# A change to a kernel

A Trainium2 kernel in Tile. Each change is traced through the code before it is run; then its result is given, and at the end why.

## The inputs

From the reference program:

~~~python
D_MODEL = 1024
BATCH = 1
SEQ = 1024
DEPTH = 1
CTX_LEN = 256
GRID_W = 64
RET_HEADS = 4
RET_DK = 128
RET_DV = 128
RET_QK = RET_HEADS * RET_DK
RET_V = RET_HEADS * RET_DV
DIFF_HEADS = 4
DIFF_HD = 64
DIFF_DV = 2 * DIFF_HD
DIFF_QK = DIFF_HEADS * 2 * DIFF_HD
DIFF_V = DIFF_HEADS * DIFF_DV
MIX_WIDTH = RET_V + DIFF_V
IN_COLS = 2 * RET_QK + 2 * RET_V + 2 * DIFF_QK + DIFF_V
D_FF = 2816
CONV_WIDTH = 3
CHUNK = 128
Q_BLOCK = 128
ROPE_BASE = 10000.0
EPS = 1e-6
GN_EPS = 1e-5
N_MOD = 6
kernel_name = "hybrid_retention_diffattn_dit_layer"
_drawn_inputs = setup_inputs
def setup_inputs(seed: int = 0) -> dict:
    key = jax.random.key(seed)
    ks = jax.random.split(key, 20)
    f32 = jnp.float32
    D = D_MODEL
    a = 5.0 + jnp.arange(RET_HEADS, dtype=f32)
    base_logit = jnp.log(2.0 ** a - 1.0)
    return {
        "x": jax.random.normal(ks[0], (BATCH, SEQ, D), f32),
        "c": jax.random.normal(ks[1], (BATCH, D), f32),
        "ctx": jax.random.normal(ks[2], (BATCH, CTX_LEN, D), f32),
        "c_ctx": jax.random.normal(ks[3], (D,), f32),
        "w_mod": jax.random.normal(ks[4], (DEPTH, D, N_MOD * D), f32) * (0.5 * D ** -0.5),
        "b_mod": jax.random.normal(ks[5], (DEPTH, N_MOD * D), f32) * 0.02,
        "norm1_g": 1.0 + 0.02 * jax.random.normal(ks[6], (DEPTH, D), f32),
        "w_in": jax.random.normal(ks[7], (DEPTH, D, IN_COLS), f32) * D ** -0.5,
        "ret_decay_logit": base_logit[None, None, :] + 0.1 * jax.random.normal(ks[8], (DEPTH, 2, RET_HEADS), f32),
        "ret_gn_g": 1.0 + 0.02 * jax.random.normal(ks[9], (DEPTH, 2, RET_V), f32),
        "diff_lambda": 0.1 * jax.random.normal(ks[10], (DEPTH, 4, DIFF_HD), f32),
        "diff_subln_g": 1.0 + 0.02 * jax.random.normal(ks[11], (DEPTH, DIFF_V), f32),
        "w_out": jax.random.normal(ks[12], (DEPTH, MIX_WIDTH, D), f32) * MIX_WIDTH ** -0.5,
        "norm2_g": 1.0 + 0.02 * jax.random.normal(ks[13], (DEPTH, D), f32),
        "w_up": jax.random.normal(ks[14], (DEPTH, D, 2 * D_FF), f32) * D ** -0.5,
        "conv_w": jax.random.normal(ks[15], (DEPTH, CONV_WIDTH, 2 * D_FF), f32) * CONV_WIDTH ** -0.5,
        "conv_b": 0.02 * jax.random.normal(ks[16], (DEPTH, 2 * D_FF), f32),
        "w_down": jax.random.normal(ks[17], (DEPTH, D_FF, D), f32) * D_FF ** -0.5,
        "final_g": 1.0 + 0.02 * jax.random.normal(ks[18], (D,), f32),
    }
def setup_inputs(seed=0):
    import zlib
    import numpy as np
    out = dict(_drawn_inputs(seed))
    spreads = {}
    factors = {'norm1_g': 6.214,
     'ret_gn_g': 8.0,
     'diff_lambda': 5.072,
     'diff_subln_g': 8.0,
     'norm2_g': 8.0,
     'conv_b': 8.0,
     'final_g': 2.903}
    for name, (base, spread) in spreads.items():
        noise = np.random.default_rng([zlib.crc32(name.encode()), seed]).standard_normal(out[name].shape)
        drawn = base * np.exp(spread * noise) if base else spread * noise
        out[name] = __import__('jax').numpy.asarray(drawn.astype(out[name].dtype))
    for name, factor in factors.items():
        out[name] = (out[name] * factor).astype(out[name].dtype)
    return out
~~~

## The kernel

This version passes the check below. Parts that the changes do not touch are left out, as marked.

~~~python
import itertools
from contextlib import ExitStack, nullcontext
import concourse.bass as bass
import concourse.tile as tile
from concourse import mybir
from concourse._compat import with_exitstack
F32 = mybir.dt.float32
F32R = mybir.dt.float32r
BF16 = mybir.dt.bfloat16
AF = mybir.ActivationFunctionType
ALU = mybir.AluOpType
AX = mybir.AxisListType
PSUM = bass.MemoryType.PSUM
DRAM = bass.MemoryType.DRAM
P = 128
D = 1024
KD = D // P
L = 1024
NT = L // P
LC = 256
NTC = LC // P
LK = LC + L
NKT = LK // P
H = 4
# ... lines 25 to 44 left out
K_K = K_M + 2 * P
NCONST = K_K + 2 * H
R_BMOD = 0
R_GN = 6144
R_FG = R_GN + 1024
R_DEC = R_FG + 1024
# ... lines 51 to 56 stand in the diff
OPS = dict(S="scores", M="least", E="exp", R="ratio", C="combine", T="turn", K="turned", V="values", O="out", Q="square", f="rstd", n="norm", Y="final", h="high", l="low")
TAU = dict(S0=0.6383, M0=1.1607, E0=1.3358, S1=0.0000, M1=0.2496, E1=0.5394, R=1.5264, C=1.9075, T0=2.7282, K0=2.9894, T1=2.0034, K1=2.3845, T2=2.5020, K2=2.8031, V0=3.2166, V1=3.3979, V2=3.4379, O=3.5960, Q=3.7453, f=4.1465, n=4.3243, Y=4.9985, h=5.1177, l=5.1770)
FORCE = (mybir.EngineType.PE, mybir.EngineType.DVE, mybir.EngineType.Activation, mybir.EngineType.SP)
def r32(ap):
    return ap.bitcast(F32)
@with_exitstack
def kernel_body(
# ... lines 64 to 74 left out
    w_out: bass.AP,
# ... lines 76 to 78 left out
):
# ... lines 80 to 82 left out
    edge = ctx.enter_context(tc.tile_pool(name="edge", bufs=1, side="right"))
    dr = ctx.enter_context(tc.tile_pool(name="dr", bufs=1, space=DRAM))
# ... lines 85 to 96 left out
    def rsqrt(out_ap, in_ap, mul, eps, n):
        nc.vector.tensor_scalar(out=out_ap, in0=in_ap, scalar1=mul, scalar2=eps, op0=ALU.mult, op1=ALU.add)
        return nc.gpsimd.tensor_tensor(out=out_ap, in0=out_ap, in1=mhalf[:, :n], op=ALU.pow).ins
    def in_order(start, engines=FORCE, end=None):
        last = {}
        for ins in nc.cur_bb.bb.instructions[start:end]:
            if ins.engine not in engines:
                continue
            if ins.engine in last:
                tc.add_manual_dep(ins, last[ins.engine].name, mybir.DependencyInfo(mybir.DependencyClass.NoSync, mybir.DependencyReason.DATA), reason="order")
            last[ins.engine] = ins
# ... lines 108 to 113 left out
    rqk_d = [dr.tile([P, NT, 4, P], F32, name=f"rqk{h}") for h in range(H)]
    kvg_d = [dr.tile([P, H, 4, 2, P], F32, name=f"kvg{g}") for g in range(NKT // 2)]
    ROW_KB, ROW_V, ROW_G, ROW_KF = 0, 1, 2, (3, 2)
    g1_d = dr.tile([P, D], F32, name="g1d")
    g2_d = dr.tile([P, D], F32, name="g2d")
    dq_d = [dr.tile([2, 64, 2, L], F32, name=f"dq{h}") for h in range(H)]
    dk_d = [dr.tile([2, 64, 2, LK], F32, name=f"dk{h}") for h in range(H)]
    dv_d = dr.tile([LK, 512], F32, name="dvd")
    x1_d = [dr.tile([P, D], F32, name=f"x1d{t}") for t in range(NT)]
    M = NF // 2
# ... lines 124 to 130 stand in the diff
    aload = ctx.enter_context(ExitStack())
    with ExitStack() as p1:
        pctx = p1.enter_context(ExitStack())
        late = p1.enter_context(ExitStack())
        wr = late.enter_context(tc.tile_pool(name="wr", bufs=2, side="right"))
        raws = ExitStack()
        xr = raws.enter_context(tc.tile_pool(name="xr", bufs=1, side="right"))
# ... lines 138 to 140 left out
        ps_a = psl.enter_context(tc.tile_pool(name="psa1", bufs=2, space=PSUM))
        pst = psx.enter_context(tc.tile_pool(name="pst1", bufs=3, space=PSUM))
        ps_b = psx.enter_context(tc.tile_pool(name="psb1", bufs=3, space=PSUM, side="right"))
        mm_tiles = [itertools.cycle([ps_a] * 2 + [ps_b] * 3)]
        def mm_tile(name):
            return next(mm_tiles[0]).tile([P, 512], F32, name=name, tag="mm")
# ... lines 147 to 158 left out
        def slice_load(src):
            n = next(n_slices)
            raw = raw_pools[n % len(raw_pools)]().tile([P, 2, 512], F32, name="raw")
            nc.sync.dma_start(out=raw, in_=src)
            pool = slice_pools[n % len(slice_pools)]()
            whi = pool.tile([P, 2, 512], F32R, name="whi")
            wlo = pool.tile([P, 2, 512], F32R, name="wlo")
            return raw, whi, wlo
        def split_slice(raw, whi, wlo):
            nc.scalar.copy(whi, raw)
            nc.vector.tensor_tensor(out=wlo, in0=raw, in1=r32(whi), op=ALU.subtract)
        def stream_parts(b):
            sl = []
            def load():
                kk = len(sl)
                sl.append(slice_load(w_in[b][:, 2 * kk : 2 * kk + 2, :]))
                return sl[-1]
# ... lines 176 to 178 left out
        def stream_block(b):
            get, load = stream_parts(b)
# ... lines 181 to 187 left out
        def load_rope(kind):
            rtab = rp.tile([P, 2, L], F32, name="rtab")
            nc.sync.dma_start(out=rtab, in_=rope[:, kind])
            return rtab
        def load_kvg(h, g, nm, r0, n, bufs=3):
# ... lines 193 to 211 left out
        class Step:
# ... lines 213 to 221 left out
            def first_state(self):
# ... lines 223 to 227 left out
                for c in range(NTC):
                    dst = rt.tile([P, P], F32, name="Sf")
# ... lines 230 to 249 left out
            def update(self, nxt):
                pu = pst.tile([P, P], F32, name="puf", tag="tr")
                mm(pu, self.kk, self.v, start=True, stop=True)
                nxt.S = rt.tile([P, P], F32, name="Sf")
                state_step(nxt.S, self.S, pu, self.h, 0)
# ... lines 255 to 281 left out
        def states_before():
# ... lines 283 to 285 left out
            def ask():
                if pairs:
                    waiting.append(load_kvg(*pairs.pop(0), "b", ROW_KB, 2, bufs=5))
# ... lines 289 to 291 left out
        def states_after(seq, waiting, ask):
            kv = ahead = prev = Sb = None
            for h, c in seq + [(None, None)]:
# ... lines 295 to 300 left out
                if cur is not None:
# ... lines 302 to 304 left out
                    if cc == 1:
                        prev = None
                        Sb = sb.tile([P, NT, P], F32, name="Sb") if hc < H - 1 else rt.tile([P, NT, P], F32, name="Sb", bufs=1)
                        Sbs.append(Sb)
                    dst = rt.tile([P, P], F32, name="S0", tag="Sf") if cc == 1 else Sb[:, NT - 1 if cc == 0 else cc - 3, :]
                    state_step(dst, prev, pu, hc, 1)
                    prev = dst
                if c is not None:
                    yield
        def context_keys(h):
            steps["ctx"] = load_kvg(h, 0, "c", ROW_V, 2, 1)
        def outputs():
            n_steps = H * NT
            for n in range(-2, n_steps + 4):
# ... lines 319 to 324 left out
                yield
                if 0 <= n < n_steps:
                    steps[n].output()
                yield
                if 0 <= n < n_steps and n % NT < NT - 1:
                    steps[n].update(steps[n + 1])
                if new and (n + 1) % NT == 0:
                    steps[n + 1].first_state()
                if 0 <= n + 2 < n_steps and (n + 2) % NT == 0:
                    context_keys((n + 2) // NT)
                if 0 <= n - 1 < n_steps:
# ... lines 336 to 350 stand in the diff
                for k in range(KD):
                    passes(pt, lhs(t, k), wget(k, 0, 512), k == 0, k == KD - 1)
                    tick()
                finish(t, pt)
        def store_to(dst, func=AF.Copy, scale=1.0, c0=0, center=False):
            def fin(t, pt):
                st = ev.tile([P, 4, P], F32, name="st", bufs=3)
                nc.scalar.activation(st.rearrange("p h e -> p (h e)"), pt, func, scale=scale)
                if center:
# ... lines 360 to 362 left out
                    nc.vector.tensor_tensor(out=st, in0=st, in1=mu.unsqueeze(2).to_broadcast([P, 4, P]), op=ALU.subtract)
                nc.sync.dma_start(out=dst(c0 + t), in_=st)
# ... lines 365 to 370 left out
        def decayed(xa, h, hf):
            o = er.tile([P, 4, 2, P], F32, name="xq", tag="xhl")
            for d in range(2):
                nc.gpsimd.tensor_tensor(out=o[:, :, d], in0=xa.rearrange("p (t l) -> p t l", l=P), in1=qd[:, h, d].unsqueeze(1).to_broadcast([P, 4, P]), op=ALU.mult)
            nc.sync.dma_start(out=rqk_d[h][:, 4 * hf : 4 * hf + 4, 2:4], in_=o)
        def split_store(src, dst):
            n = src.shape[-1]
            hl = er.tile([P, 2, 512], F32R, name="xhl")
            nc.scalar.copy(hl[:, 0, :n], src)
            nc.vector.tensor_tensor(out=hl[:, 1, :n], in0=src, in1=r32(hl[:, 0, :n]), op=ALU.subtract)
            newest["sp"] = nc.sync.dma_start(out=dst.rearrange("m p a l -> (m p) a l"), in_=r32(hl[:, :, :n])).ins
        def rotated(pt, dst, rtab, blk, scale, col0, h, hf):
            xa = er.tile([P, 512], F32, name="xa")
            xb = er.tile([P, 512], F32, name="xb")
            for q in range(P // blk):
                o = (q ^ 1) * blk
                nc.scalar.activation(xb[q * blk : (q + 1) * blk, :], pt[o : o + blk, :], AF.Copy, scale=scale)
            cs = rtab[:, 0, hf * 512 : (hf + 1) * 512]
            sn = rtab[:, 1, hf * 512 : (hf + 1) * 512]
            nc.vector.scalar_tensor_tensor(out=xa, in0=pt, scalar=scale, in1=cs, op0=ALU.mult, op1=ALU.mult)
# ... lines 391 to 407 left out
        def transposed(wget, dst, rtab, blk, scale, col0, order, nat=False, also=None):
            todo = []
            for h, hf in order:
# ... lines 411 to 416 left out
                xa = rotated(pt, dst, rtab, blk, scale, col0, h, hf)
# ... lines 418 to 455 left out
        def modulated2(i):
            acc = maccs.pop(i)
            if i in (0, 3):
                dst = g1_d if i == 0 else g2_d
# ... lines 460 to 478 left out
        with ExitStack() as p0:
            xp = p0.enter_context(tc.tile_pool(name="xp", bufs=1))
# ... lines 481 to 493 left out
            def row_sums(d):
                prs[d] = ps_b.tile([P, 512], F32, name="pr", tag="mm")
                raw = wts.pop(d)
# ... lines 497 to 536 left out
            wget, load = stream_parts(2)
# ... lines 538 to 546 left out
            def feature(d):
                raw = xraw[:, d, :]
# ... lines 549 to 566 left out
            def context_rows():
                raws.close()
                cp = pctx.enter_context(tc.tile_pool(name="cp", bufs=1, side="right", reuse_waits="tile"))
                cT.extend(cp.tile([P, KD, LC], F32R, name=f"cT{a}") for a in range(2))
# ... lines 571 to 581 left out
            raw, whi, wlo = load()
# ... lines 583 to 626 left out
            part = [pool.tile([P, 512], F32, name="pn", tag="mm") for pool in (ps_a, ps_a, ps_b, ps_b)]
            xc, halves2, n_pinned = [], second_half(), None
            squared = {1: (None, 4, 5), 2: (6, None, None), 3: (7, None, None)}
            for d in range(KD):
# ... lines 631 to 638 left out
                if d == 4:
                    n_pinned = len(nc.cur_bb.bb.instructions)
                    for t in range(NTC):
                        xc.append(xp.tile([P, D], F32, name=f"xc{t}"))
# ... lines 643 to 675 left out
        er = p1.enter_context(tc.tile_pool(name="er", bufs=2, reuse_waits="tile"))
        rp = p1.enter_context(tc.tile_pool(name="rp", bufs=1, reuse_waits="tile"))
        rc = late.enter_context(tc.tile_pool(name="rc", bufs=1, reuse_waits="tile"))
# ... lines 679 to 684 left out
        m2p = m2c.enter_context(tc.tile_pool(name="m2p", bufs=1, reuse_waits="tile"))
        raw_pools.append(lambda: m2p)
        slice_pools.append(lambda: m2p)
        rtab = load_rope(1)
# ... lines 689 to 701 left out
        with tc.tile_pool(name="rc0", bufs=1) as r0:
# ... lines 703 to 723 left out
            nc.scalar.activation(ez, ez, AF.Exp)
# ... lines 725 to 736 left out
            nc.scalar.activation(cd, lg, AF.Exp, scale=float(P))
            for h in range(H):
                for d in range(2):
                    l1 = lg[:, d * H + h : d * H + h + 1]
                    nc.scalar.activation(dec[:, h, d, :], dec[:, h, d, :], AF.Exp, scale=l1)
                    nc.vector.tensor_tensor(out=dec[:, h, d, :], in0=dec[:, h, d, :], in1=mk[:, d, :], op=ALU.mult)
                    nc.scalar.activation(qd[:, h, d, :], qd[:, h, d, :], AF.Exp, scale=l1)
                    nc.scalar.activation(kd[:, h, d : d + 1], kd[:, h, d : d + 1], AF.Exp, scale=l1)
        wg = stream_block(1)
        rtab = load_rope(0)
        natural(wg, ctx_lhs, range(NTC), context_decayed)
        transposed(wg, [q[:, :, 1] for q in rqk_d], rtab, 64, RET_SCALE, 0, by_head, True)
        wg = stream_block(0)
        transposed(wg, [q[:, :, 0] for q in rqk_d], rtab, 64, 1.0, 0, by_head, also=decayed)
        beside(iter(()), 0.0)
        raw_pools.pop()
        slice_pools.pop()
        pctx.close()
        m2c.close()
        rtx = p1.enter_context(ExitStack())
        sb = rtx.enter_context(tc.tile_pool(name="sb", bufs=H - 1, side="right", reuse_waits="tile"))
        rt = rtx.enter_context(tc.tile_pool(name="rt", bufs=2, side="right", reuse_waits="tile"))
# ... lines 759 to 768 stand in the diff
        mm_tiles[0] = itertools.cycle([ps_a])
        transposed(wg, dq_d, rtab, 32, -DIFF_SCALE, 0, by_head[-TAIL - 2 : -TAIL])
        beside(iter(()), 0.0)
        rtx.close()
        late.close()
        psx.close()
        def loads(name, bufs=1, **kw):
            return aload.enter_context(tc.tile_pool(name=name, bufs=bufs, side="right", reuse_waits="tile", **kw))
# ... lines 777 to 779 left out
        at0 = first_aT.enter_context(tc.tile_pool(name="at0", bufs=2, side="right", reuse_waits="tile"))
        pss = {m: loads(f"pss{m}", space=PSUM) for m in (1, 0)}
        n_units = NT * H
        units = {}
        class Unit:
            def __init__(self, i):
# ... lines 786 to 788 left out
                self.mt = al.tile([P, 2], F32, name="mt", bufs=3)
                self.s = al.tile([P, 2], F32, name="sa", bufs=5)
                self.pa, self.p, self.pt, self.aT = {}, {}, {}, None
            def scores(self, m):
                self.pa[m] = pss[m].tile([P, 1536], F32, name="pA")
                qs = slice(self.qt % 4 * P, (self.qt % 4 + 1) * P)
                for c0, c1 in ((0, 512), (512, 1024), (1024, LK)):
                    for i in range(2):
                        mm(self.pa[m][:, c0:c1], self.q[:, i, m, qs], self.k[:, m, c0:c1], start=(i == 0), stop=(i == 1))
            def least(self, m):
# ... lines 799 to 805 stand in the diff
                nc.vector.scalar_tensor_tensor(out=self.r, in0=self.r, scalar=self.s[:, 0:1], in1=nlam, op0=ALU.mult, op1=ALU.mult)
            def combine(self):
                nc.vector.scalar_tensor_tensor(out=self.p[0], in0=self.p[1], scalar=self.r, in1=self.p[0], op0=ALU.mult, op1=ALU.add)
            def turn(self, g):
                self.pt[g] = psa.tile([P, 4, P], F32, name="pt", tag="s", bufs=2)
                for i in range(min(4, NKT - 4 * g)):
                    nc.tensor.transpose(self.pt[g][:, i, :], self.p[0][:, (4 * g + i) * P : (4 * g + i + 1) * P], ident)
            def turned(self, g):
                if self.aT is None:
                    self.aT = (at if self.i > 1 else at0).tile([P, NKT, P], F32, name="aT")
                n = min(4, NKT - 4 * g)
                nc.scalar.copy(self.aT[:, 4 * g : 4 * g + n, :], self.pt[g][:, :n, :])
# ... lines 818 to 822 left out
            def out(self):
                self.o = at.tile([P, P], F32, name="oa")
                nc.scalar.copy(self.o, self.pv)
            def square(self):
                self.ss = at.tile([P, 1], F32, name="ssa")
                jk = at.tile([P, P], BF16, name="jka")
                nc.scalar.activation(jk, self.o, AF.Square, accum_out=self.ss)
                self.e = at.tile([P, 1], F32, name="e")
                nc.gpsimd.tensor_tensor(out=self.e, in0=self.s[:, 0:1], in1=self.s[:, 0:1], op=ALU.mult)
            def rstd(self):
                nc.vector.scalar_tensor_tensor(out=self.ss, in0=self.e, scalar=EPS * P, in1=self.ss, op0=ALU.mult, op1=ALU.add)
                self.pool_ins = nc.gpsimd.tensor_tensor(out=self.ss, in0=self.ss, in1=mhalf[:, :1], op=ALU.pow)
            def norm(self):
                nc.scalar.activation(self.o, self.o, AF.Copy, scale=self.ss)
            def final(self):
                self.y = yraw("y12" if self.qt < 4 else "y22", self.h)[:, self.qt % 4 * P : (self.qt % 4 + 1) * P]
                self.py = psa.tile([P, P], F32, name="pty", tag="s", bufs=2)
                nc.tensor.transpose(self.py, self.o, ident)
            def high(self):
                nc.scalar.activation(self.y, self.py, AF.Copy, scale=self.gain)
            def low(self):
                if self.qt == 3:
                    opb[self.h] = op_tile("b", self.h)
                    nc.scalar.copy(opb[self.h][:, 0, :], yraw("y12", self.h))
                    later.append(dict(out=opb[self.h][:, 1, :], in0=yraw("y12", self.h), in1=r32(opb[self.h][:, 0, :]), op=ALU.subtract))
                if self.qt == 7:
                    s2, y22, y12 = (yraw(n, self.h) for n in ("s2", "y22", "y12"))
# ... lines 850 to 855 left out
        def load(i):
            h, qt = divmod(i, NT)
            ms = ((1, 2), (0, 1)) if i == 0 else ((0, 2),)
            behind = iter(FIRST_LOADS if i == 0 else ())
            def spaced():
                n = next(behind, None)
                return nullcontext() if n is None else tc.issue_after(steps[n].pool_ins)
            if qt == 0:
                cur["k"] = ak[h % 2].tile([P, 2, LK], F32R, name="ks")
            if qt % 4 == 0:
                cur["q"] = (aq0, aq1)[qt // 4].tile([P, 2, 2, 4 * P], F32R, name="qhl")
            if qt % 4 == 0:
                for a in range(2):
                    with spaced():
                        nc.gpsimd.dma_start(out=cur["q"][a * 64 : (a + 1) * 64], in_=dq_d[h].rearrange("m p a l -> p a m l")[:, :, :, qt * P : (qt + 4) * P])
            if qt == 0:
                for m0, m1 in ms:
                    for a in range(2):
                        with spaced():
                            nc.gpsimd.dma_start(out=cur["k"][a * 64 : (a + 1) * 64, m0:m1], in_=dk_d[h].rearrange("m p a l -> p a m l")[:, a, m0:m1])
            if qt == 0:
                cur["v"] = av.tile([P, NKT, P], F32, name="va")
                nc.gpsimd.dma_start(out=cur["v"], in_=dv_d[:, h * P : (h + 1) * P].rearrange("(c p) e -> p c e", p=P))
            return dict(cur)
# ... lines 880 to 889 left out
        class LastQueries:
            def __init__(self, h, hf):
                self.h, self.hf = h, hf
                self.pt = ps_a.tile([P, 512], F32, name="pl", tag="mm")
                self.xa = er.tile([P, 512], F32, name="xa")
                self.xb = er.tile([P, 512], F32, name="xb")
# ... lines 896 to 909 left out
                self.hl = er.tile([P, 2, 512], F32R, name="xhl")
# ... lines 911 to 918 left out
            def rotated_on_gpsimd(self):
                for q in range(4):
                    nc.sync.dma_start(out=self.xb[q * 32 : (q + 1) * 32, :], in_=self.xa[(q ^ 1) * 32 : ((q ^ 1) + 1) * 32, :])
                self.hl = er.tile([P, 2, 512], F32R, name="xhl")
                done = []
                for o, a, b, op in (
                    (self.xa, self.xa, self.cs, ALU.mult),
                    (self.xb, self.xb, self.sn, ALU.mult),
                    (self.hl[:, 0, :], self.xa, self.xb, ALU.add),
                    (self.xa, self.xa, self.xb, ALU.add),
                    (self.hl[:, 1, :], self.xa, r32(self.hl[:, 0, :]), ALU.subtract),
                ):
                    done.append(nc.gpsimd.tensor_tensor(out=o, in0=a, in1=b, op=op).ins)
# ... lines 932 to 957 left out
        begin(2, "E1", "S0")
        in_order(start, FORCE[:3])
        last_sum = qb.rotated_on_gpsimd()
        qb.store()
        psl.close()
# ... lines 963 to 969 stand in the diff
        return [op_tile(tag, k, f"{name}{k}") for k in range(4)]
    PLACES = dict(s2=0, s3=2, y12=4, y22=6)
    raw_tiles = {}
    def yraw(n, k):
        key = n, k // 2
        if key not in raw_tiles:
# ... lines 976 to 1043 stand in the diff
        psa = p2.enter_context(tc.tile_pool(name="psa", bufs=1, space=PSUM, reuse_waits="tile"))
        start = len(nc.cur_bb.bb.instructions)
        order = sorted(TAU.items(), key=lambda it: it[1] % 1.0)
        for n in range(n_units + 8):
            if 2 < n < n_units:
                units[n] = Unit(n)
                vars(units[n]).update(fore[n])
            for op, t in order:
# ... lines 1052 to 1060 stand in the diff
                ak.append(loads("ak1"))
            if n + 3 < n_units:
                with tc.issue_after(units[n - 5].pool_ins.ins) if n >= 5 else nullcontext():
                    fore.append(load(n + 3))
        in_order(start)
        tc.add_manual_dep(last_sum, units[0].pool_ins.ins.name, mybir.DependencyInfo(mybir.DependencyClass.NoSync, mybir.DependencyReason.DATA), reason="order")
    while later:
        next_op()
    aload.close()
    wrS.close()
    ctx_r = ctx.enter_context(ExitStack())
    wst = ctx_r.enter_context(tc.tile_pool(name="wst", bufs=2, side="right"))
    wop = ctx_r.enter_context(tc.tile_pool(name="wop", bufs=6, side="right"))
    def split_op(src):
        hi = wop.tile([P, 4, P], F32R, name="whi")
        lo = wop.tile([P, 4, P], F32R, name="wlo")
        nc.scalar.copy(hi, src)
        nc.vector.tensor_tensor(out=lo, in0=src, in1=r32(hi), op=ALU.subtract)
        return hi, lo
    def raw_load(name, src, pool=None):
        o = (pool or wst).tile([P, KD, P], F32, name=name)
        nc.sync.dma_start(out=o, in_=src)
# ... lines 1083 to 1089 left out
    x1hp = rawp.enter_context(tc.tile_pool(name="x1h", bufs=1, side="right"))
    rwp = rawp.enter_context(tc.tile_pool(name="rwp", bufs=1, side="right"))
    x1lS = ExitStack()
    x1lp = x1lS.enter_context(tc.tile_pool(name="x1l", bufs=1, side="right"))
    xo = x1lS.enter_context(tc.tile_pool(name="xo", bufs=1, side="right"))
    x1 = [(x1lp if t < 4 else x1hp).tile([P, D], F32, name=f"x1_{t}") for t in range(NT)]
    raw0 = rwp.tile([P, KD, 512], F32, name="raw0")
# ... lines 1097 to 1106 left out
    def turned(hf, d, raw, on_act):
        pt = turn_tile[0]()
        for i in range(4):
            nc.tensor.transpose(pt[:, i * P : (i + 1) * P], x1[4 * hf + i][:, d * P : (d + 1) * P], ident)
        if on_act:
            nc.scalar.activation(raw, pt, AF.Identity, scale=m2[:, 1, d : d + 1], bias=m2[:, 0, d : d + 1])
        else:
            nc.vector.tensor_scalar(out=raw, in0=pt, scalar1=m2[:, 1, d : d + 1], scalar2=m2[:, 0, d : d + 1], op0=ALU.mult, op1=ALU.add)
    def split_to(src, tt, c):
        nc.scalar.copy(tt[c][:, 0, :], src)
        nc.vector.tensor_tensor(out=tt[c][:, 1, :], in0=src, in1=r32(tt[c][:, 0, :]), op=ALU.subtract)
    def turned0():
        for d in range(KD):
            turned(0, d, raw0[:, d, :], d % 2 == 0)
            split_to(raw0[:, d, :], (B11, B21)[d // 4], d % 4)
            yield
    NPRE = 3
    NSUM = 2
    def up_load(j):
        return raw_load("wra", w_up[j]), raw_load("wrb", w_up[j + NF], third_b if j == NSUM else None)
    def sums_in_place(a, b):
        a1, a2, b1, b2 = a[:, 0:4, :], a[:, 4:8, :], b[:, 0:4, :], b[:, 4:8, :]
        nc.gpsimd.tensor_tensor(out=b1, in0=b1, in1=b2, op=ALU.add)
        nc.gpsimd.tensor_tensor(out=a1, in0=b1, in1=a1, op=ALU.subtract)
        nc.gpsimd.tensor_tensor(out=a2, in0=a2, in1=a1, op=ALU.subtract)
    C = 512
    left, right = slice(0, C), slice(C, D)
    with ExitStack() as p3:
        psr = p3.enter_context(tc.tile_pool(name="psr", bufs=1, space=PSUM, side="right", reuse_waits="tile"))
        pso = p3.enter_context(tc.tile_pool(name="pso", bufs=1, space=PSUM, reuse_waits="tile"))
        def others(name):
            return [(psr if r < 2 else pso).tile([P, C], F32, name=f"{name}{r}", tag=f"o{r}") for r in range(4)]
        def out_product(ps, r, y, w, first):
            rs = slice(r * P, (r + 1) * P)
            for k in range(4):
                passes(ps, (y[k][:, 0, rs], y[k][:, 1, rs]), (w[k][:, 0, :], w[k][:, 1, :]), first and k == 0, k == 3, not first)
                tick()
        def to_x1(t, cols, ps):
            nc.vector.tensor_tensor(out=x1[t][:, cols], in0=ps, in1=x1[t][:, cols], op=ALU.add)
        def split_into(o, src):
            nc.scalar.copy(o[:, 0, :], src)
            nc.vector.tensor_tensor(out=o[:, 1, :], in0=src, in1=r32(o[:, 0, :]), op=ALU.subtract)
        def c_ops(n):
            o = [wst.tile([P, 2, C], F32R, name=n, tag=("wra", "wrb")[k % 2]) for k in range(4)]
            for k in range(4):
                split_into(o[k], yraw(n, k))
            return o
# ... lines 1154 to 1160 stand in the diff
            for k in range(4):
                split_into(o[k], srcs[k])
            return o
        for r in range(2):
            psr.tile([P, C], F32, name="spare", tag=f"o{r}")
        chain = [psr.tile([P, C], F32, name=f"oc{r}", tag=f"c{r}") for r in (3, 0, 1, 2)]
        chain = chain[1:] + chain[:1]
        for r in range(4):
            out_product(chain[r], r, a_ops, u_ops, True)
# ... lines 1170 to 1180 stand in the diff
            to_x1(r, left, other[r])
        t1o = split_all("v", "t1o", t1raw)
        s1o = split_all("a", "s1o", [yraw("s2", k) for k in range(4)])
# ... lines 1184 to 1200 stand in the diff
        t4o = split_all("v", "t4o", t4raw)
        B11 = [op_tile("r", k, f"B11{k}") for k in range(4)]
        B21 = [op_tile("r", 4 + k, f"B21{k}") for k in range(4)]
        turn_tile = [lambda c=itertools.cycle(range(2)): psr.tile([P, 512], F32, name="pt3", tag=f"o{next(c)}")]
        beside(turned0(), 0.5, -3.0)
        for r in range(4):
            out_product(chain[r], r, s3o, t3o, False)
# ... lines 1208 to 1210 left out
        raws = [up_load(j) for j in range(NSUM)]
        sums_in_place(*raws[0])
        for r in (3, 0, 1, 2):
            out_product(chain[r], r, y22o, t4o, False)
            to_x1(4 + r, left, chain[r])
            scaled = norm2(4 + r)
        with tc.issue_after(scaled):
            sums_in_place(*raws[1])
        beside(iter(()), 0.0)
    x1lS.close()
    ctx_t = ctx.enter_context(ExitStack())
    cmb = ctx_t.enter_context(tc.tile_pool(name="cmb", bufs=1, reuse_waits="tile"))
    psA = ctx_r.enter_context(tc.tile_pool(name="psA", bufs=4, space=PSUM, reuse_waits="tile"))
    psB = ctx_r.enter_context(tc.tile_pool(name="psB", bufs=2, space=PSUM, reuse_waits="tile"))
# ... lines 1225 to 1250 stand in the diff
            less(b21, b21, b11)
            split_to(b21, T4, c)
            yield
    def bank(name, pool=None):
        return (next(bank_cycle) if pool is None else pool).tile([P, 512], F32, name=name, tag="bank")
    def first_sum(chain, second):
        ua = cmb.tile([P, L], F32, name="ua", bufs=2)
        nc.scalar.copy(ua[:, :512], chain)
        nc.vector.tensor_tensor(out=ua[:, :512], in0=second, in1=ua[:, :512], op=ALU.add)
        return ua
    def combined(j):
        a, b = raws.pop(0)
        a1, a2, b1, b2 = a[:, 0:4, :], a[:, 4:8, :], b[:, 0:4, :], b[:, 4:8, :]
        if j < NSUM:
            s3 = cmb.tile([P, 4, P], F32, name="cmb", bufs=3)
            nc.gpsimd.tensor_tensor(out=s3, in0=b2, in1=a1, op=ALU.subtract)
            return dict(p3=a2, p4=b2, p5=b1, p6=a1, p7=s3)
        s1, s2, s3 = [cmb.tile([P, 4, P], F32, name="cmb", bufs=3) for _ in range(3)]
        nc.gpsimd.tensor_tensor(out=s1, in0=b1, in1=b2, op=ALU.add)
        nc.gpsimd.tensor_tensor(out=s2, in0=s1, in1=a1, op=ALU.subtract)
        nc.gpsimd.tensor_tensor(out=s3, in0=a1, in1=b1, op=ALU.subtract)
        nc.gpsimd.tensor_tensor(out=b1, in0=a2, in1=s2, op=ALU.subtract)
        return dict(p1=a1, p2=a2, p3=b1, p4=b2, p5=s1, p6=s2, p7=s3)
    chain, second, first, fifth, third = {}, {}, {}, {}, {}
    ops = [combined(j) for j in range(NSUM)]
# ... lines 1276 to 1282 stand in the diff
        second[j] = bank("second", psB)
        product(second[j], early[j][1], B21, True)
        if j < 2:
            split_ahead += [split_op(ops[i][("p5", "p3")[j]]) for i in range(NSUM)]
            first[j] = first_sum(chain[j], second[j])
    pstS.close()
    psC = ctx_r.enter_context(tc.tile_pool(name="psC", bufs=2, space=PSUM, side="right"))
    for j, pool in enumerate((psA, psC)):
        fifth[j] = bank("fifth", pool)
        product(fifth[j], split_ahead[j], T1, True)
    for j, pool in enumerate((psB, psC)):
        third[j] = bank("third", pool)
        product(third[j], split_ahead[NSUM + j], B22, True)
    beside(iter(()), 0.0)
# ... lines 1297 to 1299 left out
    with ExitStack() as p4:
        up = p4.enter_context(tc.tile_pool(name="up", bufs=2, side="right", reuse_waits="tile"))
        def conv_tap(i, idx):
            return cl[:, COL_CW + i * 44 + idx : COL_CW + i * 44 + idx + 1]
        def conv_middle(u, idx):
            t = up.tile([P, L], F32, name="tconv", bufs=4)
            nc.scalar.activation(t, u, AF.Identity, scale=conv_tap(1, idx), bias=cl[:, COL_CB + idx : COL_CB + idx + 1])
# ... lines 1307 to 1311 left out
        third_b = p4.enter_context(tc.tile_pool(name="third_b", bufs=1, side="right", reuse_waits="tile"))
        raws.append(up_load(NSUM))
# ... lines 1314 to 1331 left out
        class Block:
# ... lines 1333 to 1340 left out
            def split(self, *ps):
                for p in ps:
                    self.halves[p] = split_op(self.ops[p])
            def op(self, p):
                if p not in self.halves:
                    self.split(p)
                return self.halves.pop(p)
# ... lines 1348 to 1485 left out
        for m in range(2):
            pa = flat(raw_load("wra", a_d[0][m].rearrange("p c (a b) -> p (c a) b", b=P)))
# ... lines 1488 to 1500 left out
    with ExitStack() as p5:
        dop = p5.enter_context(tc.tile_pool(name="dop", bufs=2, side="right", reuse_waits="tile"))
        fin = p5.enter_context(tc.tile_pool(name="fin", bufs=1, side="right", reuse_waits="tile"))
        wres = p5.enter_context(tc.tile_pool(name="wres", bufs=1, reuse_waits="tile"))
        slots = itertools.cycle(("wra", "wrb"))
        def a_pair(i, m, n=2, alone=False):
            raw = raw_load(next(slots), a_d[i][m].rearrange("p c (a b) -> p (c a) b", b=P)) if n == 2 else wst.tile([P, KD, P], F32, name=next(slots))
            if n == 1:
                nc.sync.dma_start(out=raw[:, 0:4, :], in_=a_d[i][m][:, 0, :].rearrange("p (a b) -> p a b", b=P))
            raw = flat(raw)[:, : n * C]
# ... lines 1511 to 1516 left out
        def less(o, a, b):
            nc.vector.tensor_tensor(out=o, in0=a, in1=b, op=ALU.subtract)
# ... lines 1519 to 1522 left out
        W = {}
# ... lines 1524 to 1547 left out
        def add_to(pd, r, c):
            for t in range(4):
                dst = acc[4 * r + t][:, halves[c]]
# ... lines 1551 to 1555 left out
        def gated(t, c, src=None, xt=None):
            if xt is None:
                xt = x1_half(t, c)
            dst = acc[t][:, halves[c]]
            nc.vector.tensor_tensor(out=dst, in0=dst if src is None else src, in1=g2bc[:, halves[c]], op=ALU.mult)
            nc.vector.tensor_tensor(out=dst, in0=dst, in1=xt, op=ALU.add)
# ... lines 1562 to 1577 left out
        for m in range(M):
            s2, s1 = a_pair(1, m)
            t1 = split1(W[m, 0, 0])
# ... lines 1581 to 1592 left out
        for m in range(M):
            s3, s4 = a_pair(2, m)
# ... lines 1595 to 1611 left out
        def right_half(t, o):
            dst = acc[t][:, C:]
            nc.vector.tensor_tensor(out=dst, in0=o, in1=dst, op=ALU.add)
            squared(t, 1)
        def gained(r):
            dst = acc[r][:, C:]
# ... lines 1618 to 1716 left out
~~~

## The check

Each version is built for the chip and then run in the instruction-level simulator with its race detector on. The run must end, and the outputs must be finite and agree with the reference within bounds. A version can fail by a data race, a semaphore race, a deadlock, NaN or inf, wrong values, a read of memory that it has not written, or a refusal by the build. The simulator fills memory that was never written with NaN and refuses most reads of bytes that still belong to an earlier tile. Tile gives a tile its slot at its first write; tiles of one tag take their slots in the order in which the code first writes them, while other ready work may be reordered; a deadlock over slots is found when the kernel is built.

## Change 1, to the kernel above

~~~diff
--- before.py
+++ after.py
@@ -51,6 +51,7 @@
 R_LAM = R_DEC + 8
 TAIL = 2
 GAP = 128
+PREP_RATE, PREP_DUE = 0.4, -8.0
 SPARE = (16, 4)
 MOD_TICKS = 7
 FIRST_LOADS = (22, 23, 25, 26, 28, 30)
@@ -124,7 +125,8 @@
     a_d = [[dr.tile([P, 2, 512], F32, name=f"ad{i}_{m}") for m in range(M)] for i in range(3)]
     a_d.append([dr.tile([P, 2, 512], F32, name=f"ad3_{m}") for m in range((M + 1) // 2)])
     yr_d = [dr.tile([P, H, 2, 512], F32, name="yrd0"), dr.tile([P, H, 512], F32, name="yrd1")]
-    wt_d = {b: [dr.tile([P, 512], F32, name=f"wtd{b}{c}") for c in range(4)] for b in ("t1", "t2", "t3", "t4")}
+    wt_d = {b: [dr.tile([P, 512], F32, name=f"wtd{b}{c}") for c in range(4)] for b in ("w11", "t1", "t2", "t3", "t4")}
+    w2_d = [dr.tile([P, 2, 512], F32, name=f"w2d{c}") for c in range(4)]
     m2 = kp.tile([P, 2, KD], F32, name="m2")
     nlam = kp.tile([P, 1], F32, name="nlam")
     subg = kp.tile([P, H], F32, name="subg")
@@ -336,15 +338,53 @@
                     steps[n - 1].gate()
                 yield
         side = {"g": iter(()), "rate": 0.0, "due": 0.0}
+        along = {"g": iter(()), "rate": 0.0, "due": 0.0}
         def tick():
-            side["due"] += side["rate"]
-            while side["due"] >= 1.0:
-                side["due"] -= 1.0
-                next(side["g"], None)
+            for one in (side, along):
+                one["due"] += one["rate"]
+                while one["due"] >= 1.0:
+                    one["due"] -= 1.0
+                    next(one["g"], None)
         def beside(g, rate, due=0.0):
             for _ in side["g"]:
                 pass
             side.update(g=g, rate=rate, due=due)
+        def weight_blocks():
+            shared = rp.tile([P, 2, 2, 512], F32, name="g1", tag="rtab")
+            g1 = shared[:, 0]
+            nc.sync.dma_start(out=g1.rearrange("p n e -> p (n e)"), in_=g1_d)
+            blocks = {}
+            def load(c, i):
+                t = blocks[c, i] = shared[:, 1] if c % 2 > i else er.tile([P, 2, 512], F32, name=f"w{i}x", tag="xhl")
+                nc.sync.dma_start(out=t, in_=w_out[:, :, 4 * i + c, :].rearrange("n p e -> p n e"))
+            def gated(t, dst, src):
+                nc.gpsimd.tensor_tensor(out=t, in0=t, in1=g1, op=ALU.mult)
+                nc.gpsimd.dma_start(out=dst, in_=src)
+            def less(n, c, o, a, b):
+                nc.gpsimd.tensor_tensor(out=o, in0=a, in1=b, op=ALU.subtract)
+                nc.gpsimd.dma_start(out=wt_d[n][c], in_=o)
+            load(0, 0)
+            load(0, 1)
+            for c in range(4):
+                wa, wb = blocks[c, 0], blocks[c, 1]
+                yield
+                gated(wa, wt_d["w11"][c], wa[:, 0, :])
+                if c == 0:
+                    load(1, 0)
+                yield
+                gated(wb, w2_d[c], wb)
+                yield
+                t1, t2, t4 = (er.tile([P, 512], F32, name=n, tag=tag) for n, tag in (("t1", "xa"), ("t2", "xb"), ("t4", "xa")))
+                less("t1", c, t1, wa[:, 1, :], wa[:, 0, :])
+                yield
+                less("t3", c, wa[:, 1, :], wb[:, 1, :], wa[:, 1, :])
+                yield
+                less("t2", c, t2, wb[:, 1, :], t1)
+                yield
+                less("t4", c, t4, wb[:, 0, :], t2)
+                for n, i in ((c + 1, 1), (c + 2, 0)):
+                    if n < 4:
+                        load(n, i)
         def natural(wget, lhs, tiles, finish):
             for t in tiles:
                 pt = mm_tile("pn")
@@ -759,10 +799,13 @@
         states = states_before()
         wg = stream_block(3)
         beside(states, 36 / 58, -2.5)
+        along.update(g=weight_blocks(), rate=PREP_RATE, due=PREP_DUE)
         natural(wg, lat_lhs, range(NT), store_to(kvg_row(ROW_G), func=AF.Silu, c0=NTC))
         wg = stream_block(6)
         beside(outputs(), 1.05, -12.0)
         natural(wg, lat_lhs, range(NT), store_to(dv_row, c0=NTC))
+        for _ in along["g"]:
+            pass
         rtab = load_rope(1)
         wg = stream_block(4)
         transposed(wg, dq_d, rtab, 32, -DIFF_SCALE, 0, by_head[: -TAIL - 2])
@@ -799,7 +842,7 @@
                 nc.vector.tensor_reduce(out=self.mt[:, m : m + 1], in_=self.pa[m][:, :LK], axis=AX.X, op=ALU.min)
             def exp(self, m):
                 self.p[m] = al.tile([P, LK], F32, name=f"p{m}")
-                nc.scalar.activation(self.p[m], self.pa[m][:, :LK], AF.Exp, scale=-1.0, bias=self.mt[:, m : m + 1], accum_out=self.s[:, m : m + 1])
+                self.exp_ins = nc.scalar.activation(self.p[m], self.pa[m][:, :LK], AF.Exp, scale=-1.0, bias=self.mt[:, m : m + 1], accum_out=self.s[:, m : m + 1]).ins
             def ratio(self):
                 self.r = al.tile([P, 32], F32, name="r")[:, 0:1]
                 nc.vector.reciprocal(self.r, self.s[:, 1:2])
@@ -963,7 +1006,7 @@
     ctx_y = ctx.enter_context(ExitStack())
     opp = ctx_y.enter_context(tc.tile_pool(name="opp", bufs=1, reuse_waits="tile"))
     wrS = ExitStack()
-    wrp = wrS.enter_context(tc.tile_pool(name="wrp", bufs=2, reuse_waits="tile"))
+    wrp = wrS.enter_context(tc.tile_pool(name="wrp", bufs=7, reuse_waits="tile"))
     def op_tile(tag, k, name=None):
         return opp.tile([P, 2, 512], F32R, name=name or f"op{tag}{k}", tag=f"{tag}{k}")
     def op_tiles(tag, name):
@@ -976,68 +1019,37 @@
             raw_tiles[key] = opp.tile([P, 2, 512], F32, name=f"{n}{k // 2}", tag=f"r{PLACES[n] + k // 2}")
         return raw_tiles[key][:, k % 2, :]
     opb, later = {}, []
-    u_ops, v_ops, w_ops, a_ops = {}, {}, {}, {}
-    def weight_blocks():
+    u_ops, v_ops, a_ops = {}, {}, {}
+    def first_weights():
+        srcs = [(u_ops, "u", c, wt_d["w11"][c]) for c in range(4)] + [(v_ops, "v", c, w2_d[c][:, 0, :]) for c in range(4)]
+        raws = []
         for k in range(4):
             a_ops[k] = op_tile("a", k, "y11o")
             nc.gpsimd.dma_start(out=a_ops[k], in_=yr_d[0][:, k])
         for k in range(0, 4, 2):
             yraw("s3", k)
             nc.sync.dma_start(out=raw_tiles["s3", k // 2], in_=yr_d[1][:, k : k + 2])
-        g1 = opp.tile([P, D], F32, name="g1", tag="r1")
-        nc.sync.dma_start(out=g1, in_=g1_d)
-        raws = {}
-        blocks = {"w11": (0, 0), "w21": (0, 4), "w12": (1, 0), "w22": (1, 4)}
-        def load(c, *names):
-            for n in names:
-                half, k = blocks[n]
-                raws[c, n] = wrp.tile([P, 512], F32, name=n, bufs=1 if n == "w22" else 2)
-                nc.sync.dma_start(out=raws[c, n], in_=w_out[half][:, k + c, :])
-        def op(o, a, b, f):
-            nc.gpsimd.tensor_tensor(out=o, in0=a, in1=b, op=f)
-        def split(o, raw, a, b, f):
-            op(o[:, 0, :], a, b, f)
+        yield
+        for i in range(len(srcs) + 3):
+            if i < len(srcs):
+                raws.append(wrp.tile([P, 512], F32, name="woraw"))
+                nc.sync.dma_start(out=raws[-1], in_=srcs[i][3])
+            if i < 4:
+                s3 = yraw("s3", i)
+                for a in range(2):
+                    part = r32(a_ops[i][:, a, :])
+                    later.append(dict(out=s3, in0=(part, s3)[a], in1=(s3, part)[a], op=(ALU.subtract, ALU.add)[a]))
             yield
-            op(raw, a, b, f)
-            yield
-            op(o[:, 1, :], raw, r32(o[:, 0, :]), ALU.subtract)
-            yield
-        def kept(n, c, o, a, b):
-            op(o, a, b, ALU.subtract)
-            nc.sync.dma_start(out=wt_d[n][c], in_=o)
-        load(0, "w11", "w21", "w12", "w22")
-        for k in range(4):
-            for a in range(2):
-                s3, part = yraw("s3", k), r32(a_ops[k][:, a, :])
-                op(s3, *((part, s3, ALU.subtract) if a == 0 else (s3, part, ALU.add)))
+            if i >= 3:
+                ops, tag, c, _ = srcs[i - 3]
+                o = ops[c] = op_tile(tag, c)
+                nc.scalar.copy(o[:, 0, :], raws[i - 3])
+                later.append(dict(out=o[:, 1, :], in0=raws[i - 3], in1=r32(o[:, 0, :]), op=ALU.subtract))
                 yield
-        for c in range(4):
-            if c < 3:
-                load(c + 1, "w11", "w21", "w12")
-            w11, w21, w12, w22 = (raws[c, n] for n in ("w11", "w21", "w12", "w22"))
-            ga, gb = g1[:, :512], g1[:, 512:]
-            u_ops[c], v_ops[c], w_ops[c] = (op_tile(t, c, n) for t, n in (("u", "w11o"), ("v", "w21o"), ("w", "w22o")))
-            yield from split(u_ops[c], w11, w11, ga, ALU.mult)
-            yield from split(v_ops[c], w21, w21, ga, ALU.mult)
-            op(w12, w12, gb, ALU.mult)
-            yield
-            yield from split(w_ops[c], w22, w22, gb, ALU.mult)
-            kept("t1", c, w11, w12, w11)
-            yield
-            kept("t3", c, w12, w22, w12)
-            yield
-            kept("t2", c, w22, w22, w11)
-            yield
-            kept("t4", c, w21, w21, w22)
-            if c < 3:
-                load(c + 1, "w22")
-            yield
     def next_op():
         if later:
             nc.gpsimd.tensor_tensor(**later.pop(0))
-        else:
-            next(prep, None)
-    prep = weight_blocks()
+    prep = first_weights()
     with ExitStack() as p2:
         gap = p2.enter_context(tc.tile_pool(name="gap", bufs=1, reuse_waits="tile")).tile([P, GAP], F32, name="gap")
         at = p2.enter_context(tc.tile_pool(name="at", bufs=2, reuse_waits="tile"))
@@ -1052,9 +1064,10 @@
                 u = n - int(t)
                 if 0 <= u < n_units and (u, op) not in begun:
                     units[u].run(op)
-                if op == "f" and 5 <= n < n_units + 4:
+                if op == "f" and 4 <= n < n_units + 4:
+                    next(prep, None)
                     with tc.issue_after(units[u].pool_ins.ins):
-                        for _ in range(3):
+                        for _ in range(1 + (n > 18)):
                             next_op()
             if n == 5:
                 first_aT.close()
@@ -1154,7 +1167,7 @@
         def raw_sums(n, tag):
             o = [wop.tile([P, C], F32, name=n, tag=tag) for _ in range(4)]
             for k in range(4):
-                nc.sync.dma_start(out=o[k], in_=wt_d[n][k])
+                nc.sync.dma_start(out=o[k], in_=wt_d[n][k] if n in wt_d else w2_d[k][:, 1, :])
             return o
         def split_all(tag, name, srcs):
             o = op_tiles(tag, name)
@@ -1170,11 +1183,13 @@
             to_x1(r, left, chain[r])
         t2raw = raw_sums("t2", "whi")
         t1raw = raw_sums("t1", "wlo")
-        s2o = c_ops("s2")
+        with tc.issue_after(units[n_units - 1].exp_ins):
+            s2o = c_ops("s2")
         t2o = split_all("u", "t2o", t2raw)
-        for k in range(4):
-            for a in range(2):
-                nc.gpsimd.tensor_tensor(out=yraw("s2", k), in0=yraw("s2", k), in1=r32(a_ops[k][:, a, :]), op=ALU.add)
+        with tc.issue_after(units[n_units - 1].pool_ins.ins):
+            for k in range(4):
+                for a in range(2):
+                    nc.gpsimd.tensor_tensor(out=yraw("s2", k), in0=yraw("s2", k), in1=r32(a_ops[k][:, a, :]), op=ALU.add)
         other = others("os")
         for r in range(4):
             out_product(other[r], r, opb, v_ops, True)
@@ -1184,17 +1199,18 @@
         for r in range(4):
             out_product(chain[r], r, s2o, t2o, False)
             to_x1(r, right, chain[r])
-        t3raw = raw_sums("t3", "whi")
+        w22o = split_all("w", "w22o", raw_sums("w22", "whi"))
+        t3raw = raw_sums("t3", "wlo")
         s4o = split_all("b", "s4o", [yraw("y12", k) for k in range(4)])
         other = others("of")
         for r in range(4):
             out_product(other[r], r, s1o, t1o, True)
             to_x1(4 + r, right, other[r])
-        t4raw = raw_sums("t4", "wlo")
+        t4raw = raw_sums("t4", "whi")
         s3o = c_ops("s3")
         t3o = split_all("u", "t3o", t3raw)
         for r in range(4):
-            out_product(other[r], r, s4o, w_ops, False)
+            out_product(other[r], r, s4o, w22o, False)
             to_x1(r, right, other[r])
             norm2(r)
         y22o = split_all("a", "y22o", [yraw("y22", k) for k in range(4)])
@@ -1225,26 +1241,28 @@
     pstS = ExitStack()
     pst = pstS.enter_context(tc.tile_pool(name="pst3", bufs=2, space=PSUM, side="right", reuse_waits="tile"))
     turn_tile[0] = lambda: pst.tile([P, 512], F32, name="pt3", tag="tr")
-    T1, B22, T2, T3, T4 = (op_tiles(tag, n) for tag, n in (("b", "T1"), ("a", "B22"), ("u", "T2"), ("w", "T3"), ("v", "T4")))
+    T1, B22, T3, T4 = (op_tiles(tag, n) for tag, n in (("b", "T1"), ("a", "B22"), ("w", "T3"), ("v", "T4")))
+    T2 = []
     tmpS = ExitStack()
     tmpT = tmpS.enter_context(tc.tile_pool(name="tmpT", bufs=1, side="right"))
     def turned1():
         def less(o, a, b):
             nc.vector.tensor_tensor(out=o, in0=a, in1=b, op=ALU.subtract)
+        r12 = [t[:, c, :] for t in [opp.tile([P, 2, 512], F32, name=f"r12{i}", tag=f"u{i}") for i in range(2)] for c in range(2)]
         for c in range(4):
-            r12 = tmpT.tile([P, 512], F32, name="r12", bufs=2)
-            turned(1, c, r12, True)
-            b11 = raw0[:, c, :]
-            less(b11, r12, b11)
+            turned(1, c, r12[c], True)
+            less(raw0[:, c, :], r12[c], raw0[:, c, :])
+            split_to(raw0[:, c, :], T1, c)
             yield
-            r22 = tmpT.tile([P, 512], F32, name="r22")
+        for c in range(4):
+            r22 = tmpT.tile([P, 512], F32, name="r22", bufs=2)
             turned(1, c + 4, r22, True)
-            split_to(b11, T1, c)
             split_to(r22, B22, c)
-            less(r12, r22, r12)
-            less(b11, r22, b11)
-            split_to(r12, T3, c)
+            less(r12[c], r22, r12[c])
+            split_to(r12[c], T3, c)
+            less(raw0[:, c, :], r22, raw0[:, c, :])
             yield
+        T2.extend(op_tiles("u", "T2"))
         for c in range(4):
             b11, b21 = raw0[:, c, :], raw0[:, c + 4, :]
             split_to(b11, T2, c)
@@ -1276,7 +1294,7 @@
     split_ahead = []
     warm2 = tmpT.tile([P, 64], F32, name="warm2")
     nc.scalar.activation(warm2[:, 0:1], nlam, AF.Silu)
-    beside(turned1(), 0.36, 0.0)
+    beside(turned1(), 0.45, -1.5)
     for j in range(NPRE):
         chain[j] = bank("chain", psA)
         product(chain[j], early[j][0], B11, True)
~~~

### Trace

1. The diff, in order.
   - New constants PREP_RATE and PREP_DUE.
   - `wt_d` gains "w11", and DRAM tiles `w2_d` are added.
   - `tick` steps a second generator `along`. The new `weight_blocks` uses `rp` tag "rtab" and `er` tags "xhl", "xa", "xb". It starts beside block 3 and is drained before `load_rope(1)`.
   - `exp` keeps `exp_ins`.
   - `wrp` goes to 7 bufs. `first_weights` replaces the old preparation, and its pacing changes.
   - `raw_sums` can read `w2_d`. Two `issue_after` blocks are added. `w22o` is split late, and t3/t4 swap the tags whi/wlo.
   - `turned1` keeps r12 in opp tags u0 and u1, and `T2` is created late. Its rate becomes 0.45 with due -1.5.

2. Shapes in `weight_blocks`. `shared` is [P,2,2,512], 2048 floats, the same as rtab [P,2,L]. A w tile is 1024 floats, the same as xhl. t1, t2 and t4 are 512 floats, the same as xa and xb. No tag grows. `w_out[:, :, 4 * i + c, :]` gives halves n=0 and n=1 at row block 4i+c, so wa=(w11,w12) and wb=(w21,w22). The old table has w11=(0,0), w21=(0,4), w12=(1,0), w22=(1,4), which agrees. g1 as [P,2,512] puts columns 0-511 against half 0. All operands are SBUF and float32, which GpSimd may touch.

3. Slots. Does any load need a buffer that a later reader still holds?
   - Only (1,0) and (3,0) satisfy `c % 2 > i`, so those two go to `shared[:, 1]`.
   - First trip: (0,0) and (0,1) take both xhl slots, and (1,0) takes shared. After t4 of c=0, both c=0 tiles have had their last access, so (1,1) and (2,0) take their slots.
   - c=1: after t4, (1,1) is finished, (2,1) takes its slot, and (3,0) overwrites `shared[:, 1]` after all readers of (1,0).
   - c=2: both tiles are finished before (3,1) is loaded. c=3 loads nothing.
   - In xa, t1 and t4 hold the two slots. The next t1 follows the last read of the old one.
   
   Every wait points backward, so no cycle forms here.

4. Values. t1=w12-w11. t3 overwrites w12 with w22-w12 only after t1 has read it. t2=w22-t1 and t4=w21-t2. The removed code kept the same four. The DMA out of `wa[:, 0, :]` reads bytes that t3 does not write. Nothing rewrites wb before its slot is reused, and the reuse waits for the store to complete. The Trainium skill's DMA page says that a DMA reading another's output needs the completion semaphore. Here the DRAM handoffs go through DRAM tiles, which Tile orders.

5. Is `g1_d` written before its new, earlier read? `modulated2(0)` names it, but its call sites are left out. The side work is drained by `beside(iter(()), 0.0)` and the m2p pool is closed before block 3, and the read comes after that. The printed lines show no later writer.

6. How far does `along` run? 128 ticks at 0.4 minus 8 give 43 steps against 24 yields, so it finishes during block 6. The explicit drain covers any remainder. Later ticks call `next` on an exhausted generator with a default of None. The rtab slot is free before `load_rope(1)`.

7. `first_weights`, run through the loop. Op "f" has t=4.1465, so u=n-4. At n=4, unit 0 runs `rstd` first and so `pool_ins` exists.
   - n=4: the a_ops and s3 DMAs.
   - n=5: raw0 is loaded, two later items are added, one is popped.
   - n=8: raw3 is loaded, leaving four items, plus one from `low` of unit 3.
   - n=9: raw0's high copy, and its low part becomes sixth in the queue, popped at n=14.
   - n=16: raw7 needs an eighth buffer of seven. raw0's last reader is already traced.
   
   There are 20 yields, so v_ops[3] is made at n=23, before the last call at n=35. `while later` empties the queue before `wrS.close()`.

8. Forced order. Can `add_manual_dep(last_sum, units[0].pool_ins...)` close a cycle with work now at n=4? `last_sum` waits for unit 0's power. The new DMAs are traced after that instruction, and unit 0's `rstd` reads none of their tiles. The SP and ACT chains run in trace order, and raw7's wait for a GpSimd read at n=14 points backward as well. The graph stays acyclic.

9. Slower pacing. The opb item queued at n=8 is now popped at n=13, while `low` of unit 7 runs at n=12. Could y12 be altered first? If that branch appends to `later`, the queue is first-in first-out and the order holds. Those lines (850-855) are left out. The printed branch above them sends its GpSimd work through `later`, and the printed lines show no direct write to y12 there.

10. Old g1 used tag "r1". Its removal leaves s2, and later B11, in r0 and r1. `wrp` was 2+2+2+1=7 tiles of 2 KiB and is still 7.

11. Phase 3. whi holds t2, then w22, then t4; wlo holds t1, then t3, with six buffers each. Each group is split before the group that needs its slots. `w22o` takes tag w, which is unused until then, and T3 follows its product. "w22" is not in `wt_d`, so `w2_d[k][:, 1, :]` is read, which is gated w22. Both `issue_after` anchors precede their blocks in the trace.

12. `turned1`. r12 entries 0..3 cover tiles u0 and u1. T1=r12-b11 is split in the first loop. The second loop gives T3=r22-r12 and T2=r22-T1 in raw0. The third loop gives T4=b21-T2. These are the old formulas. `T2.extend(op_tiles("u", "T2"))` extends a real list, after r12's last read.

13. T1 and B22 are read by `fifth` and `third` before the final drain. Are they written by then? The `product` body is left out. With four ticks each, six products give 24. The old rate finished B22[3] at step 8, tick 23. The new one needs 9.5/0.45, tick 22, and T1[3] comes at step 4, tick 13. For any count of 19 or more the new schedule is not behind the old one.

14. Weighing. No certain fault was met. The riskiest new access is the B22[3] read in `third`, closed by `beside(turned1(), 0.45, -1.5)`, which reaches step 8 one tick earlier than before. What remains in doubt is the unseen branch of `low` under slower pacing and the unseen writer of `g1_d`. The forecast is a pass.

Verdict before the run: it passes the check (chance of passing: 82 in 100).

### Result

The version passed the check.

## Why change 1 passed

A near version produced NaN or inf:

~~~text
NonfiniteError: wtdw110_144 has 65536 nan elements, 100%
~~~

From that version to this one (the hunks that bear on the fault; 3 others are left out):

~~~diff
--- before.py
+++ after.py
@@ -52,4 +52,5 @@
 TAIL = 2
 GAP = 128
+PREP_RATE, PREP_DUE = 0.4, -8.0
 SPARE = (16, 4)
 MOD_TICKS = 7
@@ -338,13 +339,51 @@
                 yield
         side = {"g": iter(()), "rate": 0.0, "due": 0.0}
+        along = {"g": iter(()), "rate": 0.0, "due": 0.0}
         def tick():
-            side["due"] += side["rate"]
-            while side["due"] >= 1.0:
-                side["due"] -= 1.0
-                next(side["g"], None)
+            for one in (side, along):
+                one["due"] += one["rate"]
+                while one["due"] >= 1.0:
+                    one["due"] -= 1.0
+                    next(one["g"], None)
         def beside(g, rate, due=0.0):
             for _ in side["g"]:
                 pass
             side.update(g=g, rate=rate, due=due)
+        def weight_blocks():
+            shared = rp.tile([P, 2, 2, 512], F32, name="g1", tag="rtab")
+            g1 = shared[:, 0]
+            nc.sync.dma_start(out=g1.rearrange("p n e -> p (n e)"), in_=g1_d)
+            blocks = {}
+            def load(c, i):
+                t = blocks[c, i] = shared[:, 1] if c % 2 > i else er.tile([P, 2, 512], F32, name=f"w{i}x", tag="xhl")
+                nc.sync.dma_start(out=t, in_=w_out[:, :, 4 * i + c, :].rearrange("n p e -> p n e"))
+            def gated(t, dst, src):
+                nc.gpsimd.tensor_tensor(out=t, in0=t, in1=g1, op=ALU.mult)
+                nc.gpsimd.dma_start(out=dst, in_=src)
+            def less(n, c, o, a, b):
+                nc.gpsimd.tensor_tensor(out=o, in0=a, in1=b, op=ALU.subtract)
+                nc.gpsimd.dma_start(out=wt_d[n][c], in_=o)
+            load(0, 0)
+            load(0, 1)
+            for c in range(4):
+                wa, wb = blocks[c, 0], blocks[c, 1]
+                yield
+                gated(wa, wt_d["w11"][c], wa[:, 0, :])
+                if c == 0:
+                    load(1, 0)
+                yield
+                gated(wb, w2_d[c], wb)
+                yield
+                t1, t2, t4 = (er.tile([P, 512], F32, name=n, tag=tag) for n, tag in (("t1", "xa"), ("t2", "xb"), ("t4", "xa")))
+                less("t1", c, t1, wa[:, 1, :], wa[:, 0, :])
+                yield
+                less("t3", c, wa[:, 1, :], wb[:, 1, :], wa[:, 1, :])
+                yield
+                less("t2", c, t2, wb[:, 1, :], t1)
+                yield
+                less("t4", c, t4, wb[:, 0, :], t2)
+                for n, i in ((c + 1, 1), (c + 2, 0)):
+                    if n < 4:
+                        load(n, i)
         def natural(wget, lhs, tiles, finish):
             for t in tiles:
@@ -761,8 +800,11 @@
         wg = stream_block(3)
         beside(states, 36 / 58, -2.5)
+        along.update(g=weight_blocks(), rate=PREP_RATE, due=PREP_DUE)
         natural(wg, lat_lhs, range(NT), store_to(kvg_row(ROW_G), func=AF.Silu, c0=NTC))
         wg = stream_block(6)
         beside(outputs(), 1.05, -12.0)
         natural(wg, lat_lhs, range(NT), store_to(dv_row, c0=NTC))
+        for _ in along["g"]:
+            pass
         rtab = load_rope(1)
         wg = stream_block(4)
~~~

The easiest place to break is the DRAM handoff. `first_weights` reads `wt_d["w11"][c]` and `w2_d[c][:, 0, :]`, and `raw_sums` later reads t1 to t4 and `w2_d[k][:, 1, :]`. Their only printed writers are the stores in the new `weight_blocks`: `gated(wa, wt_d["w11"][c], wa[:, 0, :])`, `gated(wb, w2_d[c], wb)` and the four `less` calls.

The near version lacks that generator, its `along.update(...)` and its drain. Its message, `wtdw110_144 has 65536 nan elements, 100%`, names the c=0 tile: 128 x 512 = 65536, so no element was written. The deciding rule is the check's own: memory never written is NaN.

Here, 128 ticks at 0.4 less 8 give 43 calls, and 25 finish the generator. `for _ in along["g"]: pass` would issue any remainder before the attention readers are traced. All w11, w2 and t1 to t4 tiles for c = 0 to 3 therefore have a traced writer before their reader, and Tile supplies the semaphore that the Trainium skill's DMA page requires when one DMA reads what another wrote.

Three other hunks also differ between the versions and are not printed; the message names only a tile that the printed hunks fill.

On a chip. No chip run of this version is shown, and a pass in the simulator leaves that open.

The trace in hindsight. The forecast was right. Steps 4 and 6 carry it: the values with their stores, then 24 yields against 43 calls plus the drain. Step 11 adds the w22 read. The trace never set the w11 store beside its first read as a question, and step 14 ranked the B22 read as riskiest instead of the DRAM handoff that the near version broke. Step 5 rested on the unseen call sites of `modulated2`, step 9 on the unseen branch of `low`, and step 13 on an assumed four ticks per `product`. The pass settles for this build and simulator that `g1_d` is written in time, that y12 is not altered too early, and that T1 and B22 are ready.

To carry over. When a change moves the preparation of weights into DRAM tiles read by a later phase, list each tile and index read, find the store that fills it, and check that the generator issuing the stores is started and drained before the first reader.
